# A change to a kernel

A Trainium2 kernel in raw Bass. Each change is traced through the code before it is run; then its result is given, and at the end why.

## The inputs

From the reference program:

~~~python
D_MODEL = 1024
BATCH = 1
SEQ = 128
DEPTH = 2
DEC_BATCH = 1
DEC_SEQ = 256
PAST_LEN = 128
GRID_W = 64
N_HEADS_NA = 8
HEAD_DIM_NA = 64
WIN_H = 8
WIN_W = 16
N_HEADS_MLA = 8
QK_NOPE_DIM = 64
QK_ROPE_DIM = 32
V_HEAD_DIM = 64
Q_LORA_RANK = 256
KV_LORA_RANK = 128
D_NA = N_HEADS_NA * HEAD_DIM_NA
D_MLA = N_HEADS_MLA * V_HEAD_DIM
D_MIX = D_NA + D_MLA
PROJ_SPLITS = (D_NA, 2 * D_NA, 3 * D_NA, 3 * D_NA + Q_LORA_RANK, 3 * D_NA + Q_LORA_RANK + KV_LORA_RANK)
D_IN_PROJ = 3 * D_NA + Q_LORA_RANK + KV_LORA_RANK + QK_ROPE_DIM
N_EXPERTS = 16
N_EXPERT_GROUPS = 4
EXPERTS_PER_GROUP = N_EXPERTS // N_EXPERT_GROUPS
GROUP_SCORE_K = 2
TOP_K = 2
D_EXPERT = 512
ROPE_THETA = 10000.0
RMS_EPS = 1e-6
Q_BLOCK = 128
NA_SCALE = HEAD_DIM_NA ** -0.5
MLA_SCALE = (QK_NOPE_DIM + QK_ROPE_DIM) ** -0.5
kernel_name = 'natten_mla_grouped_moe_prefix_dit'
~~~

The reference program's inputs, by name, type and shape:

~~~text
x_prompt: float32 [1, 128, 1024]
x_sample: float32 [1, 256, 1024]
cache_nat_k: float32 [1, 2, 128, 8, 64]
cache_nat_v: float32 [1, 2, 128, 8, 64]
cache_mla_ckv: float32 [1, 2, 128, 128]
cache_mla_krope: float32 [1, 2, 128, 32]
c: float32 [1, 1024]
c_ctx: float32 [1024]
norm1_g: float32 [2, 1024]
norm2_g: float32 [2, 1024]
w_ada: float32 [2, 1024, 6144]
b_ada: float32 [2, 6144]
w_in: float32 [2, 1024, 1952]
q_norm_g: float32 [2, 256]
w_uq: float32 [2, 256, 768]
kv_norm_g: float32 [2, 128]
w_ukv: float32 [2, 128, 1024]
rpb: float32 [2, 8, 15, 31]
w_out: float32 [2, 1024, 1024]
w_router: float32 [1024, 16]
b_router: float32 [16]
w_gate: float32 [2, 16, 1024, 512]
w_up: float32 [2, 16, 1024, 512]
w_down: float32 [2, 16, 512, 1024]
final_norm_g: float32 [1024]
~~~

## The kernel

This version passes the check below. Parts that the changes do not touch are left out, as marked.

~~~python
import numpy as np
import concourse.bass as bass
from concourse import mybir
from contextlib import ExitStack
P = 128
D = 1024
KD = D // P
CTX, LAT = 128, 256
TOK = CTX + LAT
NT = TOK // P
DEPTH = 2
HEADS, HD = 8, 64
# ... lines 13 to 15 left out
D_NA = HEADS * HD
# ... lines 17 to 21 left out
E_ALL, GROUPS, E_GROUP = 16, 4, 4
F = 512
CAP, MAIN, TAIL = 96, 64, 32
SPARE = (2, 6)
FIXED = 3
BIG = 4
SORTED = E_ALL - FIXED
# ... lines 29 to 42 left out
SEGS = ((0, CTX, 0), (CTX, TOK, 1))
ADA_EARLY = 4
IT_REST, IT_V, IT_QK, IT_KOUT, IT_KC, IT_CQT, IT_CKVT, IT_KRT = 0, 3, 6, 14, 15, 16, 18, 19
IT_QM, IT_VM, IT_KM, IT_QMT, ITEMS = 20, 26, 30, 38, 46
UNITS = 24
# ... lines 48 to 58 stand in the diff
def slots_of(u):
    return CAP if is_spare(u) or u >= FIXED and RANK_AT.index(u) < BIG else MAIN
class Steps:
    def __init__(self, eng, sem):
        self.eng, self.sem, self.n = eng, sem, 0
    def did(self, ins):
        ins.then_inc(self.sem, 1)
        self.n += 1
    def sync(self):
        self.eng.wait_ge(self.sem, self.n)
# ... lines 69 to 86 left out
def expert_order():
# ... lines 88 to 91 left out
    order = gate_up(0) + gate_up(1) + down(0) + gate_up(2) + down(1)
# ... lines 93 to 101 left out
        for n, key in enumerate(names):
# ... lines 103 to 110 left out
        for n, (kind, i, half) in enumerate(expert_order()):
# ... lines 112 to 128 left out
def build(nc, a, outs, scratch, h_rows, y_rows):
    f32, i32 = mybir.dt.float32, mybir.dt.int32
    ALU, ACT, AX = mybir.AluOpType, mybir.ActivationFunctionType, mybir.AxisListType
    with ExitStack() as ctx:
        arena = ctx.enter_context(nc.sbuf_tensor("arena", [P, 53104], f32))
        top = [0]
        def take(n):
            at = top[0]
            top[0] += n
            assert top[0] <= 53104, top[0]
            return arena[:, at:at + n]
        def tiles(ap, n):
            return ap.rearrange("p (a b) -> p a b", a=n)
        ring = take(BASE_SMALL * SMALL)
        loads = plan_loads()
        xT = tiles(take(KD * TOK), KD)
        hT_flat = take(KD * TOK)
        hT = tiles(hT_flat, KD)
        wide = take(KD * TOK)
        xn = tiles(wide, KD)
# ... lines 149 to 172 left out
        bias = tiles(bias_flat, HEADS)
        k_out = take(D_NA)
        htok = tiles(latent_flat[:, 0:3072], NT)
        hg = tiles(latent_flat[:, 3072:3072 + KD * CAP], KD)
        gated = [latent_flat[:, 3840 + 768 * i:4608 + 768 * i] for i in range(2)]
# ... lines 178 to 195 left out
        consts = take(C_N)
        ident = consts[:, C_ID:C_ID + P]
        tri = consts[:, C_TRI:C_TRI + P]
        ones = consts[:, C_ONE:C_ONE + P]
# ... lines 200 to 203 left out
        rank_at = consts[:, C_AT:C_AT + SORTED]
        tie = consts[:, C_TIE:C_TIE + SORTED]
        rank_no = consts[:, C_RANK:C_RANK + SORTED]
        j_idx = consts[:, C_J:C_J + sum(SPARE)]
        steps = consts[:, C_STEP:C_STEP + UNITS_E + 1]
        iota = consts[:, C_IOTA:C_IOTA + CAP]
# ... lines 210 to 216 stand in the diff
        vec = tiles(take(3 * 66), 3)
        cond = take(16).rearrange("p (k s) -> p k s", k=8)
        cond_e = take(16)
# ... lines 220 to 226 stand in the diff
        stat = take(6)
        rstat = vec[:, 2, 58:64]
        neg_max = take(4)
        sums = take(8)
        rsum = take(4)
# ... lines 232 to 237 stand in the diff
        rt = tiles(take(10 * 48), 10)
        work = take(2 * sum(SPARE) * E_ALL)
# ... lines 240 to 245 stand in the diff
        sort = latent_flat[:, 6528:6528 + 3 * SORTED * SORTED + 4 * SORTED]
        last_two = sort[:, 0:4 * NT].rearrange("p (j c) -> p j c", c=2)
        above_e, at_rank, spread_e = (sort[:, SORTED * SORTED * i:SORTED * SORTED * i + SORTED * SORTED].rearrange("p (e r) -> p e r", e=SORTED)
                                      for i in range(3))
        key, rank_e, order_f = (sort[:, 3 * SORTED * SORTED + SORTED * i:3 * SORTED * SORTED + SORTED * i + SORTED] for i in range(3))
        pick = vec[:, 2, 24:24 + 6 * NT]
# ... lines 252 to 254 left out
        order = ctx.enter_context(nc.sbuf_tensor("order", [P, SORTED], i32))
        row_i = ctx.enter_context(nc.sbuf_tensor("row_i", [P, 2 * UNITS_E], i32))
        psum = ctx.enter_context(nc.psum_tensor("psum", [P, 8, 512], f32))
        bank = [psum[:, b, :] for b in range(8)]
        def sem(name):
            return ctx.enter_context(nc.semaphore(name))
        consts_in, rows_in, x_in, router_in, pad_in = (sem(n) for n in ("consts_in", "rows_in", "x_in", "router_in", "pad_in"))
        cache_in = sem("cache_in")
        pad_zero, rpb_stored, bias_in, bias_ready, kr_zero = (sem(n) for n in (
            "pad_zero", "rpb_stored", "bias_in", "bias_ready", "kr_zero"))
        x_ps, x_evac = sem("x_ps"), sem("x_evac")
        vec_ps, vec_ready, cond_ready, eps_ready = sem("vec_ps"), sem("vec_ready"), sem("cond_ready"), sem("eps_ready")
        cond_exp = sem("cond_exp")
        cond_zero, ada_ps, ada_rows_ready, fold_ps = sem("cond_zero"), sem("ada_ps"), sem("ada_rows_ready"), sem("fold_ps")
        slot_full = [sem(f"slot_full{i}") for i in range(NSMALL)]
        slot_free = sem("slot_free")
# ... lines 271 to 277 stand in the diff
        score_ps, max_ready, exp_ready, probT_ps, probT_act, probT_dve, o_ps, o_ready = (sem(n) for n in (
            "score_ps", "max_ready", "exp_ready", "probT_ps", "probT_act", "probT_dve", "o_ps", "o_ready"))
        wo_ps, x_updated = sem("wo_ps"), sem("x_updated")
        part_ps, part_rows, htok_ps, htok_ready = sem("part_ps"), sem("part_rows"), sem("htok_ps"), sem("htok_ready")
        logit_ps, logit_exp, hot_ready, rank_ps, routed = (sem(n) for n in (
            "logit_ps", "logit_exp", "hot_ready", "rank_ps", "routed"))
        ordered = sem("ordered")
        cum_zero, hots_ready, rows_ps, rows_ready = sem("cum_zero"), sem("hots_ready"), sem("rows_ps"), sem("rows_ready")
        h_stored, y_filled = sem("h_stored"), sem("y_filled")
        first_ps, first_copied = sem("first_ps"), sem("first_copied")
        first_hot_ready, last_hot_ready, last_ps, last_ready = (sem(n) for n in (
            "first_hot_ready", "last_hot_ready", "last_ps", "last_ready"))
# ... lines 290 to 296 stand in the diff
        y_hi_in, y_lo_in = [sem(f"y_hi_in{t}") for t in range(NT)], [sem(f"y_lo_in{t}") for t in range(NT)]
        y_scaled, y_mixed, scat_ps, scat_done = sem("y_scaled"), sem("y_mixed"), sem("scat_ps"), sem("scat_done")
        act_step, dve_step = sem("act_step"), sem("dve_step")
        out_free, stored_y = sem("out_free"), sem("stored_y")
        stored, y_ready, y_ps = sem("stored"), sem("y_ready"), sem("y_ps")
# ... lines 302 to 331 left out
        def row(w, k):
            n = 4 // len(w)
            return w[k % 4 // n][:, k % n, :]
# ... lines 335 to 338 left out
        def spread_at(n):
            return 4 if n else 0
        def sums_in(n):
            return bank[2] if n and n % 2 == 0 else bank[6]
        def ada_in(l, r):
            return bank[0] if l and r == 0 else bank[7]
        def mod_in(l, r):
# ... lines 346 to 361 stand in the diff
            return UNITS_E * l + u
        def spares(o):
            first = AHEAD + sum(SPARE[0:o])
# ... lines 365 to 386 left out
        def y_of(q):
            u = q % UNITS_E
            if u in LAST:
                return y_sb[0][MAIN * (u - LAST[0]):MAIN * (u - LAST[0]) + MAIN, :]
# ... lines 391 to 393 left out
        def landed_at(key):
            p, _, full = loads.at(key)
# ... lines 396 to 402 stand in the diff
                if at:
# ... lines 404 to 417 left out
        def _(sp):
            sp.dma_start(consts, a["consts"]).then_inc(consts_in, 16)
            sp.dma_start(tokx[:, 0, :], a["x_prompt"][0, :, :]).then_inc(x_in, 16)
            sp.dma_start(tokx[:, 1:3, :], a["x_sample"].rearrange("b (t p) d -> p (b t) d", p=P)).then_inc(x_in, 16)
            def load(key, dst, src):
                _, need, _ = loads.at(key)
                if need:
                    sp.wait_ge(slot_free, need)
                sp.dma_start(dst, src).then_inc(landed_at(key)[0], 16)
            def load_rows(key, src):
                _, need, _ = loads.at(key)
# ... lines 429 to 432 left out
                for i, dst in enumerate(dsts):
                    sp.dma_start(dst, src[:, n * i:n * i + n, :]).then_inc(landed_at(key)[0], 16)
            def cols(w, l, lo, hi):
                return w[l, :, lo:hi].rearrange("(k p) n -> p k n", p=P)
            def ada_weights(l, j):
                r, i = divmod(j, 4)
# ... lines 439 to 446 stand in the diff
                    load_rows(("g", l, u, half), expert_rows(a["w_gate"], l, e, half, 4))
# ... lines 448 to 451 left out
            for l in range(DEPTH):
# ... lines 453 to 467 left out
                sp.wait_ge(out_free, l + 2)
# ... lines 469 to 479 left out
                before = FIXED - 1
                for u in range(FIXED, AHEAD):
# ... lines 482 to 484 left out
                    before = e
# ... lines 486 to 513 left out
        def _(pool):
# ... lines 515 to 530 left out
            pool.memset(w_r[:, :, :], 0.0).then_inc(kr_zero, 1)
# ... lines 532 to 535 left out
            pool.dma_start(w_r[:, :, 0:E_ALL], a["w_router"].rearrange("(k p) e -> p k e", p=P)).then_inc(router_in, 16)
# ... lines 537 to 552 left out
            def biases(l):
                pool.dma_start(bias, bass.AP(scratch, l * HEADS * pitch + 5 * GRID + WIN_W - P,
                                             [[1, P], [pitch, HEADS], [1, 6 * GRID]])).then_inc(bias_in, 16)
                pool.wait_ge(bias_in, 16 * l + 16)
                b4 = bias.rearrange("p h (j c) -> p (h j) c", c=GRID)
                pool.tensor_tensor(b4, b4, mask.unsqueeze(1).to_broadcast([P, HEADS * 6, GRID]), ALU.add).then_inc(bias_ready, 1)
                pool.wait_ge(bias_ready, l + 1)
# ... lines 560 to 568 stand in the diff
                                       ALU.add).then_inc(h_ctx, 1)
            caches(0)
            biases(0)
            pool.wait_ge(x_evac, KD)
            for c in range(2):
                pool.dma_start(y_rows.ap()[TOK * c:TOK * c + TOK, :].rearrange("(p a) d -> p (a d)", p=P),
                               xT.rearrange("p k n -> p (k n)")).then_inc(y_filled, 16)
            for l in range(DEPTH):
                item_wait(pool, l, IT_KRT)
                pool.tensor_copy(kmT[HD:QKD, :, :], krT[HD:QKD, :].unsqueeze(1).to_broadcast([ROPE, HEADS, 4 * P])).then_inc(kr_spread, 1)
                item_wait(pool, l, IT_KOUT)
                pool.dma_start(outs[2][0, l, :, :, :].rearrange("p h d -> p (h d)"), k_out).then_inc(stored, 16)
# ... lines 581 to 584 left out
                pool.sem_inc(out_free, 1)
                def gather(u):
# ... lines 587 to 599 left out
                    pool.indirect_dma_start(x_of(u)[0:slots_of(u), :], None, h_rows.ap(),
                                            bass.IndirectOffsetOnAxis(ap=row_i[0:slots_of(u), u:u + 1], axis=0),
                                            bounds_check=TOK - 1, oob_is_err=False).then_inc(landed, 16)
# ... lines 603 to 640 left out
        def copy_out(eng, l, parity, lo, hi, dst, width=512, parts=P, scale=None, after=None):
            for j in range(lo, hi):
# ... lines 643 to 648 left out
                src = bank[j % 4][0:parts, 0:w]
                if len(out.shape) == 3:
                    src = src.rearrange("p (a b) -> p a b", a=out.shape[1])
# ... lines 652 to 663 left out
        def copies_latent(eng, l, parity):
            copy_out(eng, l, parity, IT_KOUT, IT_KC, lambda i: k_out)
            copy_out(eng, l, parity, IT_KC, IT_CQT, lambda i: kcT.rearrange("p a b -> p (a b)"))
            copy_out(eng, l, parity, IT_CQT, IT_CKVT, lambda i: cqT[:, i, :], width=TOK,
                     scale=lambda i: vec[:, l, 64 + i:65 + i])
# ... lines 669 to 687 left out
        def _(pe):
# ... lines 689 to 704 left out
            def release(l, items):
                pe.wait_ge(item_ps, ITEMS * l + items)
# ... lines 707 to 722 stand in the diff
                r, i = divmod(j, 4)
                w = tiles(slot(("ada", l, j)), 2)
                if i == 0:
                    pe.wait_ge(ada_rows_ready, ADA_ROUNDS * l + r)
# ... lines 727 to 733 left out
                else:
                    ins.then_inc(ada_ps, 1)
                    pe.wait_ge(ada_ps, ADA_ROUNDS * l + r + 1)
                    pe.sem_inc(slot_free, 1)
            def ada_fold(l, r):
                pe.wait_ge(ada_rows_ready, ADA_ROUNDS * l + r + 1)
# ... lines 740 to 743 left out
                ins.then_inc(fold_ps, 1)
# ... lines 745 to 756 left out
            def keep_clock(n):
                for i in range(n):
                    nc.tensor.matmul(bank[7], ident, xT.rearrange("p k n -> p (k n)")[:, 512 * i:512 * i + 512], start=True, stop=True)
# ... lines 760 to 790 left out
            def gate_up(l, u, frees=False):
# ... lines 792 to 798 left out
                def main(half):
                    for k in range(4 * half, 4 * half + 4):
                        ins = nc.tensor.matmul(bank[b][0:MAIN, :], hg[:, k, 0:MAIN], row(wg[half], k), start=(k == 0), stop=(k == KD - 1))
                        if frees and k == 0:
                            ins.then_inc(slot_free, 1)
                        ins = nc.tensor.matmul(bank[b][MAIN:P, :], hg[:, k, 0:MAIN], row(wu[half], k), start=(k == 0), stop=(k == KD - 1))
                    return ins
                def tail(half):
# ... lines 807 to 815 stand in the diff
                tails = slots_of(u) == CAP
# ... lines 817 to 827 left out
            def hidden_T(q, frees):
                pe.wait_ge(hid_ready, q + 1)
                if q:
                    pe.wait_ge(y_act, q)
# ... lines 832 to 842 stand in the diff
                pe.wait_ge(hidT_ready, q + 1)
                w = [parts(("d", l, u, i)) for i in range(2)]
                def main(half):
                    for c in range(2 * half, 2 * half + 2):
                        for j in range(2):
                            ins = nc.tensor.matmul(bank[6][MAIN * j:MAIN * j + MAIN, :], hidT[:, c, 0:MAIN], down_row(w[half], c)[:, 512 * j:512 * j + 512],
# ... lines 849 to 918 left out
            for l in range(DEPTH):
# ... lines 920 to 1085 left out
                for half in range(2):
                    loaded(("out", l, half))
                    w = tiles(slot(("out", l, half)), KD)
                    for m in range(4):
                        c = 4 * half + m
                        if c >= 2:
                            pe.wait_ge(x_updated, 8 * l + c - 1)
                        for k in range(KD):
                            if c == 0:
                                pe.wait_ge(o_ready, UNITS * l + 3 * k + 4)
# ... lines 1096 to 1129 stand in the diff
                nc.tensor.matmul(bank[5][:, 80:112], ones, hot[:, 0:32], start=False, stop=False)
# ... lines 1131 to 1139 stand in the diff
                    q, n = unit_of(l, spares(o)[0]), SPARE[o]
                    return [(xt_ps, q, n), (gu_ps, q, n), (ht_ps, q, n), (down_ps, q, n), (slot_free, freed_before(l, spares(o)[0]), 4 * n)]
                overflow(pe, owned, lambda o: experts(l, spares(o), steady=False))
                combine(l)
            for t in range(NT):
                for half in range(2):
# ... lines 1146 to 1148 left out
                    for c in range(4):
                        k = 4 * half + c
                        if t == 0:
                            pe.wait_ge(h_ctx, 2 * KD * DEPTH + k + 1)
# ... lines 1153 to 1155 left out
        def _(act):
            act.wait_ge(vec_ready, 1)
            nc.scalar.activation(cond_e, vec[:, 2, 0:16], ACT.Exp, scale=-1.0).then_inc(cond_exp, 1)
            act.wait_ge(eps_ready, 1)
            act.wait_ge(eps_wide_ready, 1)
# ... lines 1161 to 1163 left out
            def copy_rows(l, r):
                act.wait_ge(ada_ps, ADA_ROUNDS * l + r + 1)
                act.wait_ge(fold_ps, ADA_ROUNDS * l + r)
                nc.scalar.activation(ada_rows, ada_in(l, r), ACT.Copy).then_inc(ada_rows_ready, 1)
            def norm(n):
                load_table(ACT.Sqrt)
                for k in range(KD):
                    if n % 2:
                        act.wait_ge(x_updated, 8 * (n // 2) + k + 1)
                    elif n:
# ... lines 1174 to 1180 stand in the diff
                    load_table(ACT.Exp)
# ... lines 1182 to 1190 stand in the diff
                if q % UNITS_E == 0:
                    l = q // UNITS_E
                    n = slots_of(0)
                    for half in range(2):
                        act.wait_ge(first_ps, 2 * l + half + 1)
                        nc.scalar.activation(xg[0][0:n, 512 * half:512 * half + 512], bank[6 + half][0:n, :],
                                             ACT.Copy).then_inc(first_copied, 1)
                act.wait_ge(xt_ps, q + 1)
                if q % UNITS_E == 0:
                    for c, done in ((0, hg_act), (4, hg_dve)):
                        nc.scalar.activation(hg[:, c:c + 4, 0:n], bank[6 + c // 4][:, 0:4 * CAP].rearrange("p (k n) -> p k n", k=4)[:, :, 0:n],
                                             ACT.Copy).then_inc(done, 1)
                    return
                n = slots_of(q % UNITS_E)
                nc.scalar.activation(hg[:, 0:4, 0:n], bank[4][:, 0:4 * CAP].rearrange("p (k n) -> p k n", k=4)[:, :, 0:n],
                                     ACT.Copy).then_inc(hg_act, 1)
            def gate_tanh(q):
# ... lines 1208 to 1212 left out
                nc.scalar.activation(th[:, 0:n], two_banks(b)[0:64, 0:n], ACT.Tanh, scale=0.5).then_inc(tanh_ready, 1)
            def hidden_copy(q):
                act.wait_ge(ht_ps, q + 1)
                n = slots_of(q % UNITS_E)
                nc.scalar.activation(hidT[:, :, 0:n], bank[6][:, 0:4 * CAP].rearrange("p (c n) -> p c n", c=4)[:, :, 0:n],
                                     ACT.Copy).then_inc(hidT_ready, 1)
# ... lines 1219 to 1226 left out
            def experts(l, units):
                copy_slots(unit_of(l, units[0]))
                for i, u in enumerate(units):
                    gate_tanh(unit_of(l, u))
                    if u == 0:
                        act.wait_ge(last_ps, l + 1)
                        act.wait_ge(out_free, l + 2)
# ... lines 1234 to 1242 left out
            st = Steps(act, act_step)
            for l in range(DEPTH):
                act.wait_ge(out_free, l + 1)
# ... lines 1246 to 1259 left out
                nc.scalar.activation(rstat[:, 3:6], stat[:, 3:6], ACT.Sqrt, bias=eps, scale=1.0 / RANK_KV).then_inc(lora_stat, 1)
# ... lines 1261 to 1265 left out
                def exps(u):
# ... lines 1267 to 1270 left out
                    for i in range(2):
                        c = 2 * (u % 2) + i
                        ins = nc.scalar.activation(prob[:, u % 2, i, 0:n], bank[c][:, 0:n], ACT.Exp,
                                                   bias=neg_max[:, c:c + 1],
# ... lines 1275 to 1278 left out
                for u in range(UNITS):
# ... lines 1280 to 1283 left out
                    nc.scalar.activation(probT0[:, u % 2, 0:n + P], bank[4][:, 0:n + P], ACT.Copy).then_inc(probT_act, 1)
                    if u + 2 < UNITS:
                        exps(u + 2)
# ... lines 1287 to 1298 stand in the diff
                    if j % 2:
# ... lines 1300 to 1308 left out
                for t in range(NT):
                    act.wait_ge(y_hi_in[t], 16 * (l + 1))
                    nc.scalar.activation(y_hi[:, t, :], y_hi[:, t, :], ACT.Copy, scale=w_tok[:, t:t + 1]).then_inc(y_scaled, 1)
            norm(2 * DEPTH)
            for i in range(0, 2 * NT, 2):
                act.wait_ge(y_ps, i + 1)
                if i == 0:
                    act.wait_ge(h_ctx, 2 * KD * DEPTH + KD)
                if i >= 1:
                    act.wait_ge(x_evac, KD + i)
                nc.scalar.activation(tokx[:, i // 2, 0:512], bank[0], ACT.Copy).then_inc(x_evac, 1)
        @block.vector
        def _(dve):
# ... lines 1322 to 1324 left out
            for k in range(KD):
                dve.wait_ge(x_ps, k + 1)
                v.tensor_copy(xT[:, k, :], bank[k % 2][:, 0:TOK]).then_inc(x_evac, 1)
            dve.wait_ge(vec_ps, 1)
            v.tensor_copy(vec, bank[2][:, 0:3 * P].rearrange("p (a b) -> p a b", a=3)[:, :, 0:66]).then_inc(vec_ready, 1)
            dve.wait_ge(vec_ready, 1)
            v.memset(eps_wide, 1024.0 * EPS).then_inc(eps_wide_ready, 1)
# ... lines 1332 to 1338 stand in the diff
            dve.wait_ge(cond_exp, 1)
            st.did(v.tensor_scalar(cond_e, cond_e, 1.0, None, ALU.add))
            st.sync()
            st.did(v.reciprocal(cond_e, cond_e))
            st.sync()
            v.tensor_tensor(cond.rearrange("p k s -> p s k"), vec[:, 2, 0:16].rearrange("p (s k) -> p s k", s=2),
                            cond_e.rearrange("p (s k) -> p s k", s=2), ALU.mult).then_inc(cond_ready, 1)
            dve.wait_ge(cond_zero, 1)
# ... lines 1347 to 1377 stand in the diff
                s = sin[:, t - 1, :].rearrange("p (a b f) -> p a b f", a=2, b=2)
                swapped = rope_t[:, 0:heads * ROPE].rearrange("p (h a b f) -> p h a b f", h=heads, a=2, b=2)
                xv = x.rearrange("p h (a b f) -> p h a b f", a=2, b=2)
                for b in range(2):
                    for ax in range(2):
                        st.did(v.tensor_tensor(swapped[:, :, ax, b, :], xv[:, :, ax, 1 - b, :],
# ... lines 1384 to 1397 left out
            def route(l):
                dve.wait_ge(logit_exp, l + 1)
# ... lines 1400 to 1517 left out
            def spare_units(l):
# ... lines 1519 to 1526 left out
                def each(x):
# ... lines 1528 to 1591 left out
            for l in range(DEPTH):
# ... lines 1593 to 1634 left out
                def maxes(u):
# ... lines 1636 to 1644 left out
                    v.tensor_reduce(neg_max[:, c:c + 2], s2[:, :, 0:n], AX.X, ALU.max, negate=True).then_inc(max_ready, 1)
                def reciprocals(u):
                    c, cs = 2 * (u % 2), 2 * (u % 4)
                    dve.wait_ge(exp_ready, UNITS * l + u + 1)
                    v.reciprocal(rsum[:, c:c + 2], sums[:, cs:cs + 2]).then_inc(rsum_ready, 1)
# ... lines 1650 to 1652 left out
                    v.tensor_copy(rsum_rows[:, u % 2, :].rearrange("p (h d) -> p h d", h=2),
                                  rsum[:, c:c + 2].unsqueeze(2).to_broadcast([P, 2, HD])).then_inc(rsum_wide, 1)
# ... lines 1655 to 1675 left out
                dve.wait_ge(fold_ps, ADA_ROUNDS * (l + 1))
                dve.wait_ge(o_ready, UNITS * (l + 1) + 1)
# ... lines 1678 to 1683 stand in the diff
                    for lo, hi, s in SEGS:
# ... lines 1685 to 1690 stand in the diff
                experts(l, list(range(AHEAD)))
# ... lines 1692 to 1715 left out
def _constants():
# ... lines 1717 to 1722 left out
    key = np.arange(GRID)
    inside = (key[None] >= lo[:, None]) & (key[None] < lo[:, None] + WIN_W)
    c[:, C_MASK:C_MASK + GRID] = np.where(inside, 0.0, -1e30)[::-1]
    half = ROPE // 2
    freqs = (1.0 / (10000.0 ** (np.arange(0, half, 2, dtype=np.float32) / half))).astype(np.float32)
    for t in range(2):
        tok = np.arange(P) + P * t
        for ax, pos in enumerate((tok // GRID, tok % GRID)):
            ang = pos.astype(np.float32)[:, None] * freqs
            at = 32 * t + 16 * ax
# ... lines 1733 to 1739 stand in the diff
    c[:, C_E:C_E + E_ALL] = np.arange(E_ALL)
    c[:, C_STEP:C_STEP + UNITS_E + 1] = CAP * np.arange(UNITS_E + 1)
    c[:, C_IOTA:C_IOTA + CAP] = np.arange(CAP)
    for j in range(2 * NT):
        c[:, C_TOKEN + j] = P * (j % NT) + np.arange(P) + 1
        c[:, C_PLACE + j] = P * j + np.arange(P) + 1
    c[:, C_J:C_J + sum(SPARE)] = np.arange(sum(SPARE))
    for g in range(4):
        for s in range(2):
# ... lines 1749 to 1754 stand in the diff
    from concourse.bass_utils import run_bass_kernel_spmd as run
    nc = bacc.Bacc("TRN2", target_bir_lowering=False, num_devices=1)
# ... lines 1757 to 1767 left out
~~~

## The check

Each version is built for the chip and then run in the instruction-level simulator with its race detector on. The run must end, and the outputs must be finite and agree with the reference within bounds. A version can fail by a data race, a semaphore race, a deadlock, NaN or inf, wrong values, a read of memory that it has not written, or a refusal by the build. The simulator fills memory that was never written with NaN and refuses most reads of bytes that still belong to an earlier tile. The race detector takes semaphore waits and drains, with what follows from them, as order. Queue order serves between TensorE's matmuls and transposes, except in the row-tile case below; on another engine it does not order a compute instruction's write after an earlier compute instruction's read, whatever the distance. It also counts as data races, when nothing orders them, two engines on one PSUM bank and 32-partition quadrant, reads included; two matmuls from different row tiles of one tiling mode into one bank and quadrant; and two Pool instructions in which different Q7 cores both read or both write the same 16 partitions, the cores being counted from each operand's start partition. A wait on an engine's compute instruction covers its earlier compute instructions. Most reads of SBUF or PSUM bytes last written under another tensor's name are refused, padding included.

## Change 1, to the kernel above

~~~diff
--- before.py
+++ after.py
@@ -48,11 +48,12 @@
 OUT_DMAS = 4
 COND_COLS = 32
 MOD_AT = 128
+LOGIT_AT = 384
 ADA_PIECES = 12
 ADA_ROUNDS = 3
-QUART = TOK // 4
 POOL_LAT = (3, 6)
-C_ID, C_TRI, C_ONE, C_MASK, C_COS, C_SIN, C_FOLD, C_SUM, C_SLOT, C_E, C_CAP, C_J, C_STEP, C_IOTA, C_TOKEN, C_PLACE, C_AT, C_TIE, C_RANK, C_N = (
+POOL_XN = (5, 6, 7)
+C_ID, C_TRI, C_ONE, C_MASK, C_COS, C_SIN, C_FOLD, C_SUM, C_SLOT, C_E, C_SUM_LAT, C_J, C_STEP, C_IOTA, C_TOKEN, C_PLACE, C_AT, C_TIE, C_RANK, C_N = (
     0, 128, 256, 384, 448, 512, 576, 584, 600, 616, 632, 648, 656, 681, 777, 783, 789, 803, 817, 831)
 def is_spare(u):
     return u >= AHEAD
@@ -210,7 +211,7 @@
         token_no = consts[:, C_TOKEN:C_TOKEN + 2 * NT]
         place_no = consts[:, C_PLACE:C_PLACE + 2 * NT]
         fold = consts[:, C_FOLD:C_FOLD + 8].rearrange("p (g s) -> p g s", g=4)
-        sum_groups = consts[:, C_SUM:C_SUM + E_ALL]
+        sum_ctx, sum_lat = consts[:, C_SUM:C_SUM + E_ALL], consts[:, C_SUM_LAT:C_SUM_LAT + E_ALL]
         w_r = tiles(take(KD * COND_COLS), KD)
         b_r = take(E_ALL)
         rows = k_out[:, 0:3 * P]
@@ -220,7 +221,7 @@
         cond_wide = tiles(take(KD * COND_COLS), KD)
         ada_rows = take(512)
         kvg = tiles(take(2 * P), 2)
-        rstd = take(QUART)
+        rstd = take(P)
         mod = take(96).rearrange("p (c k s) -> p c k s", c=6, k=KD)
         gain = take(32).rearrange("p (n k s) -> p n k s", n=2, k=KD)
         eps = take(1)
@@ -232,6 +233,8 @@
         last_w = rstat[:, 0:NT]
         rope_t = ada_rows[:, 0:256]
         part_logits = ada_rows[:, 0:TOK]
+        w_rg = ada_rows[:, 0:KD * COND_COLS].rearrange("p (k s e) -> p k s e", k=KD, s=2)
+        rstd_sb = tiles(k_out[:, 0:TOK], NT)
         eps_wide = vec[:, 2, 64:65]
         warm = vec[:, 2, 65:66]
         pad = bias_flat[:, 0:RPB_ROWS * GRID]
@@ -240,6 +243,7 @@
         cmp = work[:, 0:4 * 48]
         rsum_rows = tiles(work[:, 0:2 * P], 2)
         group_hot = tiles(take(12), NT)
+        shift_w, shift_row = rt[:, 8, 0:2 * E_ALL], rt[:, 9, :]
         cum = [take(E_ALL + 8) for _ in range(2)]
         spare_t = work
         slot_base, cap_e = take(E_ALL), take(E_ALL)
@@ -271,7 +275,8 @@
         mod_ready = sem("mod_ready")
         sq_ready, ss_ps, std_ready, rstd_ready, rstd_ps, xn_ready, h_lat, h_ctx = (sem(n) for n in (
             "sq_ready", "ss_ps", "std_ready", "rstd_ready", "rstd_ps", "xn_ready", "h_lat", "h_ctx"))
-        h_lat_pool, eps_wide_ready = sem("h_lat_pool"), sem("eps_wide_ready")
+        h_lat_pool, eps_wide_ready, xn_pool, rstd_copied = sem("h_lat_pool"), sem("eps_wide_ready"), sem("xn_pool"), sem("rstd_copied")
+        w_rg_ready, shift_ready, shift_ps, logit_ready = sem("w_rg_ready"), sem("shift_ready"), sem("shift_ps"), sem("logit_ready")
         item_ps, item_act, item_dve = sem("item_ps"), sem("item_act"), sem("item_dve")
         lora_stat, lora_norm, kr_ready, q_roped, kr_spread = (sem(n) for n in ("lora_stat", "lora_norm", "kr_ready", "q_roped", "kr_spread"))
         bias_added, rsum_ready, rsum_wide = sem("bias_added"), sem("rsum_ready"), sem("rsum_wide")
@@ -290,7 +295,7 @@
         second_hot_ready, second_ps, second_ready = sem("second_hot_ready"), sem("second_ps"), sem("second_ready")
         xg_in, y_out = [sem(f"xg_in{i}") for i in range(2)], [sem(f"y_out{i}") for i in range(2)]
         xg_spare, y_spare = [sem(f"xg_spare{i}") for i in range(2 * DEPTH)], [sem(f"y_spare{i}") for i in range(2 * DEPTH)]
-        spare_in = [[sem(f"spare_in{i}_{c}") for c in range(4)] for i in range(2 * DEPTH)]
+        spare_in = [[sem(f"spare_in{i}_{c}") for c in range(2)] for i in range(2 * DEPTH)]
         xt_ps, hg_act, hg_dve, gu_ps, tanh_ready, silu_ready, hid_ready = (sem(n) for n in (
             "xt_ps", "hg_act", "hg_dve", "gu_ps", "tanh_ready", "silu_ready", "hid_ready"))
         ht_ps, hidT_ready, down_ps, y_act, y_dve = (sem(n) for n in ("ht_ps", "hidT_ready", "down_ps", "y_act", "y_dve"))
@@ -346,16 +351,22 @@
             return bank[3] if l and r == 0 else bank[6]
         def squares(n):
             return xn if n % 2 else hT
-        def quarters(x):
-            return x.rearrange("p (g n) -> p g n", g=4)
+        def thirds(x):
+            return x.rearrange("p (g n) -> p g n", g=NT)
+        def lat_on_pool(n, k):
+            return n > 0 and n % 2 == 0 and k in POOL_LAT
         def lat_wait(eng, n, k):
-            if n == 0:
-                eng.wait_ge(h_lat, k + 1)
-            elif k in POOL_LAT:
-                eng.wait_ge(h_lat_pool, len(POOL_LAT) * (n - 1) + POOL_LAT.index(k) + 1)
-            else:
-                before = sum(1 for j in range(k) if j not in POOL_LAT)
-                eng.wait_ge(h_lat, KD + (KD - len(POOL_LAT)) * (n - 1) + before + 1)
+            def done(pool):
+                return sum(lat_on_pool(m, j) == pool for m in range(n + 1) for j in range(KD) if m < n or j <= k)
+            pool = lat_on_pool(n, k)
+            eng.wait_ge(h_lat_pool if pool else h_lat, done(pool))
+        def xn_on_pool(n, k):
+            return n % 2 == 1 and k in POOL_XN
+        def xn_wait(eng, n, k):
+            def done(pool):
+                return sum(xn_on_pool(m, j) == pool for m in range(n + 1) for j in range(KD) if m < n or j <= k)
+            pool = xn_on_pool(n, k)
+            eng.wait_ge(xn_pool if pool else xn_ready, done(pool))
         def two_banks(b):
             return psum[:, b:b + 2, :].rearrange("p a n -> p (a n)")
         def unit_of(l, u):
@@ -396,7 +407,7 @@
             if key[0] in "gud" and len(key) == 4 and is_spare(key[2]):
                 o, i = spare_at(key[2])
                 two = key[0] != "d"
-                return spare_in[2 * key[1] + o][key[3] if two else 2 + key[3]], 16 * (1 + two) * (i + 1)
+                return spare_in[2 * key[1] + o][0 if two else 1], (64 if two else 32) * (i + 1)
             return slot_full[p], full
         def pass_over(eng, owned):
             for s, at, share in owned:
@@ -439,8 +450,7 @@
                 src = a["w_ada"][l, 2 * P * i:2 * P * i + 2 * P, 2048 * r:2048 * r + 2048]
                 load(("ada", l, j), tiles(slot(("ada", l, j)), 2), src.rearrange("(k p) n -> p k n", p=P))
             def expert_rows(w, l, e, half, n):
-                order = "a (p k) n -> p (a k) n" if n == 4 else "a (k p) n -> p (a k) n"
-                src = w[l, bass.ds(e, 1), :, :].rearrange(order, p=P)
+                src = w[l, bass.ds(e, 1), :, :].rearrange("a (p k) n -> p (a k) n", p=P)
                 return src[:, n * half:n * half + n, :]
             def gate_up_weights(l, u, e):
                 for half in range(2):
@@ -560,9 +570,13 @@
             def modulate(n):
                 l, i = divmod(n, 2)
                 pool.wait_ge(mod_ready, n + 1)
+                if n % 2:
+                    pool.wait_ge(rstd_copied, l + 1)
+                    for k in POOL_XN:
+                        pool.tensor_tensor(thirds(xn[:, k, :]), thirds(xT[:, k, :]), rstd_sb, ALU.mult).then_inc(xn_pool, 1)
                 for k in range(KD):
-                    pool.wait_ge(xn_ready, KD * n + k + 1)
-                    if k in POOL_LAT:
+                    xn_wait(pool, n, k)
+                    if lat_on_pool(n, k):
                         pool.tensor_scalar(hT[:, k, CTX:TOK], xn[:, k, CTX:TOK], gain[:, i, k, 1:2], mod[:, 3 * i, k, 1:2], ALU.mult,
                                            ALU.add).then_inc(h_lat_pool, 1)
                     pool.tensor_scalar(hT[:, k, 0:CTX], xn[:, k, 0:CTX], gain[:, i, k, 0:1], mod[:, 3 * i, k, 0:1], ALU.mult,
@@ -707,16 +721,22 @@
                 pe.sem_inc(slot_free, 1)
             def norm_sum(n, k):
                 pe.wait_ge(sq_ready, KD * n + k + 1)
-                for g in range(4):
-                    ins = nc.tensor.matmul(sums_in(n)[32 * g:32 * g + 32, 256:256 + QUART], ones[:, 0:32],
-                                           squares(n)[:, k, QUART * g:QUART * g + QUART], start=(k == 0), stop=(k == KD - 1))
+                for g in range(NT):
+                    ins = nc.tensor.matmul(sums_in(n)[32 * g:32 * g + 32, 256:256 + P], ones[:, 0:32],
+                                           squares(n)[:, k, P * g:P * g + P], start=(k == 0), stop=(k == KD - 1))
                 if k == KD - 1:
                     ins.then_inc(ss_ps, 1)
             def norm_spread(n):
                 pe.wait_ge(rstd_ready, n + 1)
-                for g in range(4):
+                for g in range(NT):
                     r = slice(32 * g, 32 * g + 32)
-                    ins = nc.tensor.matmul(bank[spread_at(n) + g][:, 0:QUART], ones[r, :], rstd[r, :], start=True, stop=True)
+                    ins = nc.tensor.matmul(bank[spread_at(n) + g][:, 0:P], ones[r, :], rstd[r, :], start=True, stop=True)
+                    if n % 2:
+                        ins = nc.tensor.matmul(bank[spread_at(n) + g][:, LOGIT_AT + 48:LOGIT_AT + 49], rstd[r, :], ones[r, 0:1], start=True, stop=True)
+                if n % 2:
+                    for g in range(NT):
+                        r = slice(32 * g, 32 * g + 32)
+                        ins = nc.tensor.matmul(bank[g][:, 0:P], ones[r, :], rstd[r, :], start=True, stop=True)
                 ins.then_inc(rstd_ps, 1)
             def ada_piece(l, j):
                 loaded(("ada", l, j))
@@ -807,9 +827,10 @@
                     for k in range(4 * half, 4 * half + 4):
                         for j in range(4):
                             w = (wg if j < 2 else wu)[half]
-                            n = 256 * (j % 2)
-                            ins = nc.tensor.matmul(bank[b + 1][TAIL * j:TAIL * j + TAIL, 0:256], hg[:, k, MAIN:CAP], row(w, k)[:, n:n + 256],
-                                                   start=(k == 0), stop=(k == KD - 1))
+                            c = 2 * (j % 2)
+                            cols = row(w, k).rearrange("p (i c) -> p i c", c=4)[:, :, c:c + 2]
+                            ins = nc.tensor.matmul(bank[b + 1][TAIL * j:TAIL * j + TAIL, 0:256].rearrange("p (i c) -> p i c", c=2),
+                                                   hg[:, k, MAIN:CAP], cols, start=(k == 0), stop=(k == KD - 1))
                     return ins
                 loaded(("g", l, u, 0))
                 loaded(("u", l, u, 0))
@@ -832,11 +853,11 @@
                     pe.wait_ge(y_dve, q)
                 out = bank[6][:, 0:4 * CAP].rearrange("p (c n) -> p c n", c=4)
                 for c in range(4):
-                    ins = nc.tensor.transpose(out[:, c, 0:MAIN], gated[q % 2][64:128, P * c:P * c + P], ident[64:128, 64:128])
+                    ins = nc.tensor.transpose(out[:, c, 0:MAIN], gated[q % 2][64:128, c:F:4], ident[64:128, 64:128])
                     if frees and c == 0:
                         ins.then_inc(slot_free, 1)
                 for c in range(2 if slots_of(q % UNITS_E) == CAP else 0):
-                    ins = nc.tensor.transpose(out[:, c:4:2, MAIN:CAP], gated[q % 2][64:128, F + P * c:F + P * c + P], ident[64:128, 64:128])
+                    ins = nc.tensor.transpose(out[:, c:4:2, MAIN:CAP], gated[q % 2][64:128, F + c:F + 2 * P:2], ident[64:128, 64:128])
                 ins.then_inc(ht_ps, 1)
             def down(l, u):
                 q = unit_of(l, u)
@@ -1096,34 +1117,44 @@
                             ins = nc.tensor.matmul(bank[4 + c % 2][:, 0:TOK], w[:, k, P * m:P * m + P], hT[:, k, :],
                                                    start=(k == 0), stop=(k == KD - 1))
                         ins.then_inc(wo_ps, 1)
+                        if c == 0:
+                            pe.wait_ge(shift_ready, l + 1)
+                            nc.tensor.matmul(bank[1][:, 0:2 * E_ALL], ones, shift_w, start=True, stop=True).then_inc(shift_ps, 1)
                         if c >= 1:
                             norm_sum(2 * l + 1, c - 1)
                     pe.wait_ge(wo_ps, 8 * l + 4 * half + 4)
                     pe.sem_inc(slot_free, 1)
-                norm_sum(2 * l + 1, KD - 1)
-                norm_spread(2 * l + 1)
+                pe.wait_ge(w_rg_ready, l + 1)
                 for k in range(KD):
                     g = COND_COLS * (k % 4)
-                    pe.wait_ge(h_ctx, 2 * KD * l + KD + k + 1)
-                    lat_wait(pe, 2 * l + 1, k)
-                    ins = nc.tensor.matmul(bank[0][g:g + COND_COLS, 0:TOK], w_r[:, k, :], hT[:, k, :], start=(k < 4), stop=(k >= 4))
+                    pe.wait_ge(x_updated, 8 * l + k + 1)
+                    ins = nc.tensor.matmul(bank[0][g:g + COND_COLS, 0:TOK], w_rg[:, k, :, :].rearrange("p s e -> p (s e)"), xT[:, k, :],
+                                           start=(k < 4), stop=(k >= 4))
                 ins.then_inc(part_ps, 1)
+                norm_sum(2 * l + 1, KD - 1)
                 pe.wait_ge(part_rows, l + 1)
                 for t in range(NT):
-                    ins = nc.tensor.matmul(bank[5][:, E_ALL * t:E_ALL * t + E_ALL], part_logits[:, P * t:P * t + P], sum_groups,
-                                           start=True, stop=True)
+                    ins = nc.tensor.matmul(bank[3][:, LOGIT_AT + E_ALL * t:LOGIT_AT + E_ALL * t + E_ALL], part_logits[:, P * t:P * t + P],
+                                           sum_lat if t else sum_ctx, start=True, stop=True)
                 ins.then_inc(logit_ps, 1)
+                norm_spread(2 * l + 1)
                 def tokens(t):
                     for half in range(2):
                         j = 2 * t + half
                         if j >= 4:
                             pe.wait_ge(htok_ready, 2 * NT * l + j - 3)
                         for c in range(4):
-                            ins = nc.tensor.transpose(bank[j % 4][:, P * c:P * c + P], hT[:, 4 * half + c, P * t:P * t + P], ident)
+                            k = 4 * half + c
+                            if t == 0:
+                                pe.wait_ge(h_ctx, 2 * KD * l + KD + k + 1)
+                            elif t == 1:
+                                lat_wait(pe, 2 * l + 1, k)
+                            ins = nc.tensor.transpose(bank[j % 4][:, P * c:P * c + P], hT[:, k, P * t:P * t + P], ident)
                         ins.then_inc(htok_ps, 1)
+                keep_clock(2)
                 tokens(0)
                 tokens(1)
-                keep_clock(3)
+                keep_clock(1)
                 pe.wait_ge(hot_ready, l + 1)
                 hot = rt[:, 4, :]
                 nc.tensor.matmul(bank[5][:, 64:112], tri, hot, start=True, stop=False)
@@ -1131,9 +1162,7 @@
                 nc.tensor.matmul(bank[5][:, 96:112], ones, hot[:, 0:16], start=False, stop=True)
                 nc.tensor.matmul(bank[5][:, 112:160], ones, hot, start=True, stop=True).then_inc(rank_ps, 1)
                 tokens(2)
-                keep_clock(1)
                 second_list(l)
-                keep_clock(1)
                 experts(l, list(range(AHEAD)))
                 pe.wait_ge(routed, l + 1)
                 def owned(o):
@@ -1174,7 +1203,7 @@
                         act.wait_ge(scat_done, 8 * (n // 2 - 1) + k + 1)
                     nc.scalar.activation(squares(n)[:, k, :], xT[:, k, :], ACT.Square).then_inc(sq_ready, 1)
                 act.wait_ge(ss_ps, n + 1)
-                nc.scalar.activation(rstd, sums_in(n)[:, 256:256 + QUART], ACT.Sqrt, bias=eps_wide, scale=1024.0 / D).then_inc(std_ready, 1)
+                nc.scalar.activation(rstd[0:32 * NT, :], sums_in(n)[0:32 * NT, 256:256 + P], ACT.Sqrt, bias=eps_wide[0:32 * NT, :], scale=1024.0 / D).then_inc(std_ready, 1)
                 if n and n % 2 == 0 and n < 2 * DEPTH:
                     copy_rows(n // 2, 0)
                 if n % 2:
@@ -1182,9 +1211,9 @@
             def modulate(l, i):
                 act.wait_ge(mod_ready, 2 * l + 1 + i)
                 for k in range(KD):
-                    if 2 * l + i and k in POOL_LAT:
+                    if lat_on_pool(2 * l + i, k):
                         continue
-                    act.wait_ge(xn_ready, 2 * KD * l + KD * i + k + 1)
+                    xn_wait(act, 2 * l + i, k)
                     nc.scalar.activation(hT[:, k, CTX:TOK], xn[:, k, CTX:TOK], ACT.Identity, bias=mod[:, 3 * i, k, 1:2],
                                          scale=gain[:, i, k, 1:2]).then_inc(h_lat, 1)
             def copy_slots(q):
@@ -1287,12 +1316,14 @@
                     if u == 9 or u == 21:
                         copy_rows(l, 1 + u // 12)
                 norm(2 * l + 1)
+                act.wait_ge(part_ps, l + 1)
+                nc.scalar.activation(part_logits, bank[0][:, 0:TOK], ACT.Copy).then_inc(part_rows, 1)
+                act.wait_ge(rstd_ps, 2 * l + 2)
+                act.wait_ge(out_free, l + 2)
+                nc.scalar.activation(rstd_sb, psum[:, 0:NT, 0:P], ACT.Copy).then_inc(rstd_copied, 1)
+                act.wait_ge(logit_ready, l + 1)
+                nc.scalar.activation(rt[:, 0, :], rt[:, 0, :], ACT.Exp, scale=-1.0).then_inc(logit_exp, 1)
                 modulate(l, 1)
-                act.wait_ge(part_ps, l + 1)
-                act.wait_ge(fold_ps, ADA_ROUNDS * (l + 1))
-                nc.scalar.activation(part_logits, bank[0][:, 0:TOK], ACT.Copy).then_inc(part_rows, 1)
-                act.wait_ge(logit_ps, l + 1)
-                nc.scalar.activation(rt[:, 0, :], bank[5][:, 0:48], ACT.Exp, scale=-1.0).then_inc(logit_exp, 1)
                 for j in range(2 * NT):
                     act.wait_ge(htok_ps, 2 * NT * l + j + 1)
                     nc.scalar.activation(htok[:, j // 2, 512 * (j % 2):512 * (j % 2) + 512], bank[j % 4], ACT.Copy).then_inc(htok_ready, 1)
@@ -1332,7 +1363,7 @@
             st = Steps(dve, dve_step)
             dve.wait_ge(consts_in, 16)
             v.tensor_copy(slot_base, consts[:, C_SLOT:C_SLOT + E_ALL]).then_inc(cum_zero, 1)
-            v.tensor_copy(cap_e, consts[:, C_CAP:C_CAP + E_ALL]).then_inc(cum_zero, 1)
+            v.memset(cap_e, float(MAIN)).then_inc(cum_zero, 1)
             for i in range(2):
                 v.memset(cum[i][:, 0:8], 0.0).then_inc(cum_zero, 1)
             dve.wait_ge(cum_zero, 4)
@@ -1347,31 +1378,57 @@
             dve.wait_ge(cond_ready, 1)
             v.tensor_copy(cond_wide[:, :, 0:2], cond).then_inc(cond_ready, 1)
             def spread_rstd(n):
-                return psum[:, spread_at(n):spread_at(n) + 4, 0:QUART]
+                return psum[:, spread_at(n):spread_at(n) + NT, 0:P]
             def norm_scale(n):
                 dve.wait_ge(std_ready, n + 1)
-                v.reciprocal(rstd, rstd).then_inc(rstd_ready, 1)
+                v.reciprocal(rstd[0:32 * NT, :], rstd[0:32 * NT, :]).then_inc(rstd_ready, 1)
+                if n % 2:
+                    dve.wait_ge(logit_ps, n // 2 + 1)
+                    st.did(v.tensor_copy(rt[:, 0, :], bank[3][:, LOGIT_AT:LOGIT_AT + 48]))
+                    st.sync()
                 dve.wait_ge(rstd_ps, n + 1)
             def normalize(n, k):
-                v.tensor_tensor(quarters(xn[:, k, :]), quarters(xT[:, k, :]), spread_rstd(n), ALU.mult).then_inc(xn_ready, 1)
+                v.tensor_tensor(thirds(xn[:, k, :]), thirds(xT[:, k, :]), spread_rstd(n), ALU.mult).then_inc(xn_ready, 1)
             def modulate(n, k):
-                dve.wait_ge(xn_ready, KD * n + k + 1)
+                xn_wait(dve, n, k)
                 i = n % 2
                 v.tensor_scalar(hT[:, k, 0:CTX], xn[:, k, 0:CTX], gain[:, i, k, 0:1], mod[:, 3 * i, k, 0:1], ALU.mult,
                                 ALU.add).then_inc(h_ctx, 1)
             def norm(n):
                 norm_scale(n)
+                if n % 2:
+                    logits(n // 2)
                 for k in range(KD):
-                    normalize(n, k)
+                    if not xn_on_pool(n, k):
+                        normalize(n, k)
                 if n % 2 == 0:
                     dve.wait_ge(fold_ps, ADA_ROUNDS * (n // 2) + 1)
                     modulation(n // 2, 0, 2)
                     gains(n // 2, 0)
+            def router_weights(l):
+                each = [P, KD, 2, E_ALL]
+                w = w_r[:, :, 0:E_ALL].unsqueeze(2).to_broadcast(each)
+                v.tensor_tensor(w_rg, w, gain[:, 1, :, :].unsqueeze(3).to_broadcast(each), ALU.mult).then_inc(w_rg_ready, 1)
+                prod = work[:, 0:KD * COND_COLS]
+                st.did(v.tensor_tensor(prod.rearrange("p (k s e) -> p k s e", k=KD, s=2), w,
+                                       mod[:, 3, :, :].unsqueeze(3).to_broadcast(each), ALU.mult))
+                st.sync()
+                v.tensor_reduce(shift_w, prod.rearrange("p (k x) -> p x k", k=KD), AX.X, ALU.add).then_inc(shift_ready, 1)
+            def shift_rows(l):
+                dve.wait_ge(shift_ps, l + 1)
+                by_tile = tiles(shift_row, NT)
+                st.did(v.tensor_copy(by_tile[:, 0, :], bank[1][:, 0:E_ALL]))
+                st.did(v.tensor_copy(by_tile[:, 1:NT, :], bank[1][:, E_ALL:2 * E_ALL].unsqueeze(1).to_broadcast([P, NT - 1, E_ALL])))
+            def logits(l):
+                r = psum[:, 4:4 + NT, LOGIT_AT + 48]
+                st.did(v.tensor_tensor(tiles(rt[:, 0, :], NT), tiles(rt[:, 0, :], NT), r.unsqueeze(2).to_broadcast([P, NT, E_ALL]), ALU.mult))
+                st.sync()
+                v.tensor_tensor(rt[:, 0, :], rt[:, 0, :], shift_row, ALU.add).then_inc(logit_ready, 1)
             def final_norm():
                 n = 2 * DEPTH
                 norm_scale(n)
                 for k in range(KD):
-                    v.scalar_tensor_tensor(quarters(hT[:, k, :]), quarters(xT[:, k, :]), vec[:, 2, 16 + k:17 + k], spread_rstd(n), ALU.mult,
+                    v.scalar_tensor_tensor(thirds(hT[:, k, :]), thirds(xT[:, k, :]), vec[:, 2, 16 + k:17 + k], spread_rstd(n), ALU.mult,
                                            ALU.mult).then_inc(h_ctx, 1)
             def rope(x, t, heads):
                 c = cos[:, t - 1, :].unsqueeze(1).to_broadcast([P, heads, ROPE])
@@ -1678,6 +1735,7 @@
                 modulation(l, 2, 6)
                 gains(l, 1)
                 dve.wait_ge(mod_ready, 2 * l + 2)
+                router_weights(l)
                 dve.wait_ge(y_filled, 32)
                 for k in range(KD):
                     dve.wait_ge(wo_ps, 8 * l + k + 1)
@@ -1685,6 +1743,8 @@
                         ins = v.scalar_tensor_tensor(xT[:, k, lo:hi], bank[4 + k % 2][:, lo:hi], mod[:, 2, k, s:s + 1], xT[:, k, lo:hi],
                                                      ALU.mult, ALU.add)
                     ins.then_inc(x_updated, 1)
+                    if k == 2:
+                        shift_rows(l)
                 dve.wait_ge(x_updated, 8 * l + 8)
                 norm(2 * l + 1)
                 route(l)
@@ -1733,7 +1793,6 @@
             c[:, C_COS + at:C_COS + at + 16] = np.concatenate([np.cos(ang), np.cos(ang)], 1)
             c[:, C_SIN + at:C_SIN + at + 16] = np.concatenate([-np.sin(ang), np.sin(ang)], 1)
     c[:, C_SLOT:C_SLOT + E_ALL] = CAP * np.arange(E_ALL) + 1
-    c[:, C_CAP:C_CAP + E_ALL] = MAIN
     c[:, C_AT:C_AT + SORTED] = [CAP * u + 1 for u in RANK_AT]
     c[:, C_TIE:C_TIE + SORTED] = SORTED - np.arange(SORTED)
     c[:, C_RANK:C_RANK + SORTED] = np.arange(SORTED)
@@ -1749,6 +1808,7 @@
             c[COND_COLS * g + s, C_FOLD + 2 * g + s] = 1.0
         for e in range(E_ALL):
             c[COND_COLS * g + e, C_SUM + e] = 1.0
+            c[COND_COLS * g + E_ALL + e, C_SUM_LAT + e] = 1.0
     return c
 def kernel(**inputs):
     import concourse.bacc as bacc
~~~

### Trace

1. Hunks in order.
   - Constants: `LOGIT_AT`, `POOL_XN`; `C_SUM_LAT` takes columns 632:648 from `C_CAP`.
   - Views: `sum_ctx`, `sum_lat`; `rstd` goes from 96 to 128 words; `w_rg` in `ada_rows`; `rstd_sb` in `k_out`; `shift_w`, `shift_row` in `rt` rows 8 and 9.
   - Semaphores: six new; `spare_in` goes from four per group to two, with counts 64 and 32.
   - Helpers: `thirds`, `lat_on_pool`, `xn_on_pool`, `xn_wait`.
   - SP: down weights use `(p k)`.
   - Pool: three `xn` products for odd n.
   - PE: norm sums in three groups; spread into banks 4-6 plus column 432, and banks 0-2 for odd n; tail columns permuted; `hidden_T` strided; shift matmul in bank 1; router on `xT` with `w_rg`; logits in bank 3; `tokens` waits; fewer `keep_clock` calls.
   - ACT: `rstd` on 96 partitions, `rstd_sb` copy, Exp in place, `modulate` later.
   - DVE: `cap_e` memset, `router_weights`, `shift_rows`, `logits`.

2. Norm arithmetic. Scale 1024/1024 and bias 1024·EPS give 32·rms. The reciprocal over 32 equal rows, summed by `ones[r, :]`, gives 1/rms. Groups 0, 1, 2 use partitions 0:32, 32:64, 64:96, and all accesses of `rstd` stop at 96. Columns 256:384 fit the bank. Nothing reads the unwritten rows.

3. Do row tiles meet in one bank? For odd n, row tile g writes bank 4+g twice (0:128 and 432:433), then bank g. Each bank sees one row tile. The second `start=True` in a bank clears bits, not data, as the Trainium skill's PSUM page states, and neither group accumulates further. `lhsT=rstd[r, :]` with `ones[r, 0:1]` yields token p's 1/rms on partition p, as `logits` needs. No conflict.

4. Banks 0-2 at that moment. Bank 0 held partial logits; PE waits on `part_rows` first. Bank 1 held the shift, read by DVE in `shift_rows` ahead of the reciprocal that raises `rstd_ready`. Bank 2 held scores, consumed before `o_ready`. Bank 6 held the sums; ACT's read precedes `std_ready`, hence `rstd_ready`. Banks 4 and 5 held Wo output, read before `x_updated`. All precede `pe.wait_ge(rstd_ready, n + 1)`.

5. Bank 3. Logits occupy 384:432. DVE copies them after `logit_ps`, while PE writes only banks 4-6 and 0-2. The next write is `tokens(1)`, half 1, after `lat_wait`; `h_lat` comes from ACT behind `logit_ready`, which follows the copy. `tokens(0)` overwrites banks 0 and 1 only after `h_ctx`, which Pool raises after `rstd_copied`. That covers ACT's three-bank read.

6. Could the new chain deadlock? PE raises `part_ps` and `ss_ps`, then waits on `part_rows`. ACT in `norm` needs `ss_ps`, then `part_ps`; both are already issued. DVE does the reciprocal, then waits on `logit_ps`, which PE raises before `norm_spread`; PE then waits on `rstd_ready`, already raised. ACT waits on `rstd_ps` and `out_free` l+2, which Pool raises before `modulate`; then on `logit_ready`, which needs only `rstd_ps`. For the shift, DVE raises `shift_ready` before its x loop, PE issues the matmul after c=0, and DVE waits at k=2 while PE's c=2 needs only `x_updated` 8l+1. No cycle.

7. Counts. `xn_wait`, n=1, k=0: `xn_ready` 9; k=4: 13; k=5: `xn_pool` 1. For n=2, k=7: `xn_ready` 21. For n=3, k=7: `xn_pool` 6. DVE raises 8, 5, 8, 5; Pool raises 3 in each odd norm. `lat_wait`, n=1, k=7: 16, and ACT now makes all eight; n=2, k=3: `h_lat_pool` 1. They agree.

8. `ada_rows`. DVE writes `w_rg` after `fold_ps` 3(l+1), so PE has finished its fold reads. ACT's removed `fold_ps` wait is implied: `part_ps` follows `w_rg_ready`, which follows that wait. ACT overwrites it as `part_logits` only after the last `w_rg` matmul. Closed by `part_ps`.

9. `w_r` is now read by DVE; is the router DMA ordered? The `router_in` wait is not printed. PE read `w_r` formerly with no such wait in its printed stretch between Wo and the router, so the order lies in omitted earlier code. DVE's `o_ready` UNITS(l+1)+1 and `fold_ps` waits stand behind PE's attention work. No printed line shows a fault.

10. `k_out`. ACT writes `rstd_sb` after `out_free` l+2, raised by Pool after the `k_out` store is issued; the lines between, where `stored` would be awaited, are left out, but ACT and SP use the same semaphore to recycle output buffers. Pool's reads precede `h_ctx`, which PE awaits before `htok_ps`, so the next layer's writers follow.

11. `xn` held squares. Pool overwrites chunks 5-7 after `rstd_copied`, which follows PE's last sum. Pool's own read of them waits on `xn_pool`. Operands start at partition 0 and are in SBUF: legal.

12. DVE steps. `shift_rows` leaves two `st.did` unsynced, but `st.sync()` in `norm_scale` waits for all before `logits` reads row 9. The product needs 256 words; `work` has 2·8·16 = 256. `logits` has one PSUM operand. `cum_zero` still reaches 4, and `cap_e` still holds 64. `sum_lat` at rows 32g+16+e matches the `(s e)` layout of 32 columns.

13. Router values: rstd·Σx·gain·w + Σmod·w equals w applied to the modulated h. The ones matmul sums partitions; tile 0 takes s=0, tiles 1 and 2 s=1.

14. Expert layout. Down row p of chunk c is feature 4p+c. Main: `c:F:4` puts feature 4p+c on partition p; c=3 gives 3..511, 128 columns. Tail: half j holds features 4i+2j+cc at column 2i+cc; `F + c:F + 2 * P:2` yields 4p+2j+c, landing in chunk c+2j through `c:4:2`. Consistent, gate and up alike.

15. `spare_in`. Four gate/up DMAs sum to 64 per unit, two down DMAs to 32, and all are awaited before use. Might unit i+1's increments fill unit i's count? The sharing among units existed with 32 and 16; loads are unit-major, and any slot freed by a unit's own use now comes after all four have landed. Ring depth is left out, so the hazard stays unproved. Four pieces must coexist; nothing printed prevents it.

16. `route` starts earlier, while ACT and Pool modulate. Its printed targets (`rt`, `sort`, `pick`, `work`) are none of `mod`, `gain`, `xn`, `hT`. Bank 5's rank matmul waits on `hot_ready`, after DVE's spread reads.

17. No fault follows from the printed lines. The riskiest new access is the spread into banks 0-2 read by ACT, closed by `rstd_copied` through `h_ctx`; the residual doubts are the shared `spare_in` counts and unseen users of `rt` rows 8 and 9. The forecast is that the version passes.

Verdict before the run: it passes the check (chance of passing: 77 in 100).

### Result

The version passed the check.

## Why change 1 passed

A near version failed with a data race:

~~~text
PsumBankConflict: PSUM bank conflict (core 0): Activation READ(psum) and the earlier DVE READ(psum) both use PSUM bank 4, partitions 0-31, and nothing orders them: the earlier instruction is DVE instruction #250 and engine Activation is only synchronized with DVE instructions through #248.
Prior Instruction I-10520 : DVE TensorTensor wait:S[rstd_ps]>=2 out=[dt.float32@arena_set+52172:[[53104, 128], [1, 48]]] in=[dt.float32@arena_set+52172:[[53104, 128], [1, 48]], dt.float32@psum_set+2480:[[4096, 128], [512, 3], [0, 16]]] op=AluOpType.mult  update:S[dve_step]++1
[cut]
~~~

From that version to this one:

~~~diff
--- before.py
+++ after.py
@@ -734,4 +734,8 @@
                     if n % 2:
                         ins = nc.tensor.matmul(bank[spread_at(n) + g][:, LOGIT_AT + 48:LOGIT_AT + 49], rstd[r, :], ones[r, 0:1], start=True, stop=True)
+                if n % 2:
+                    for g in range(NT):
+                        r = slice(32 * g, 32 * g + 32)
+                        ins = nc.tensor.matmul(bank[g][:, 0:P], ones[r, :], rstd[r, :], start=True, stop=True)
                 ins.then_inc(rstd_ps, 1)
             def ada_piece(l, j):
@@ -1317,5 +1321,5 @@
                 act.wait_ge(rstd_ps, 2 * l + 2)
                 act.wait_ge(out_free, l + 2)
-                nc.scalar.activation(rstd_sb, psum[:, 4:4 + NT, 0:P], ACT.Copy).then_inc(rstd_copied, 1)
+                nc.scalar.activation(rstd_sb, psum[:, 0:NT, 0:P], ACT.Copy).then_inc(rstd_copied, 1)
                 act.wait_ge(logit_ready, l + 1)
                 nc.scalar.activation(rt[:, 0, :], rt[:, 0, :], ACT.Exp, scale=-1.0).then_inc(logit_exp, 1)
~~~

The easiest place to break is the moment after `rstd_ps`, when ACT and DVE both read the spread reciprocals and nothing orders them. DVE's `logits` and `normalize` read banks 4 to 6; ACT's copy into `rstd_sb` waits only on `rstd_ps` and `out_free`.

In the near version ACT read `psum[:, 4:4 + NT, 0:P]`. The message names the earlier DVE TensorTensor reading `psum_set+2480`. That is 4·512 + 432, column `LOGIT_AT + 48` of bank 4, so it is the first product in `logits`. The ACT side is cut off, but the only ACT line that differs between the versions is the `rstd_sb` copy, and it read bank 4. Disjoint columns do not help: the check counts two engines on one bank and quadrant, reads included. The Trainium skill's PSUM page agrees, measuring errors and wrong data for ScalarE reads against VectorE reads.

Two pieces keep this version right. The added loop writes a second copy with `bank[g][:, 0:P]`, and ACT reads `psum[:, 0:NT, 0:P]`, so the engines use banks 0 to 2 and 4 to 6. Each bank still takes one row tile. The earlier contents of bank 0 are released by `part_rows`, and those of bank 1 by `rstd_ready`. `tokens(0)` reuses banks 0 and 1 only after `h_ctx`, which Pool raises behind `rstd_copied`.

On a chip. No chip run of this version is shown, and a pass in the simulator leaves that open.

The trace in hindsight. Steps 3 to 5 carried the forecast: one row tile per bank, old contents of banks 0 to 2 released, and reuse held behind `rstd_copied`. The trace never set ACT's read beside DVE's simultaneous reads of banks 4 to 6, so it did not say why the second spread exists; the risk named in step 17 is real but is the later overwrite. The counts in steps 7 and 12 recompute as written. Step 5 leaves out that `keep_clock(2)` may write bank 7 while DVE copies the logits, which is harmless. Step 6 on Pool's order, step 9 on `router_in`, step 10 on `stored`, step 15 on ring depth and step 16 on `route` rest on left-out lines. The pass settles those doubts for the simulator only, and only on the paths that this run took.

To carry over. When a change makes a second engine read PSUM data that another engine also reads, compare their banks and quadrants even for reads at disjoint columns. Either order the two or give each reader its own bank or its own quadrants.
